# A change to a kernel

A Trainium2 kernel in Tile. Each change is traced through the code before it is run; then its result is given, and at the end why.

## The inputs

From the reference program:

~~~python
D_MODEL = 1024
BATCH = 1
SEQ = 512
DEPTH = 1
CHUNK = 64
Q_BLOCK = 128
NORM_EPS = 1e-5
POOL_WIDTH = D_MODEL // 2
POOL_WINDOWS = (2, 4, 8, 16)
POOL_GROUPS = len(POOL_WINDOWS)
POOL_GROUP_DIM = POOL_WIDTH // POOL_GROUPS
DIFF_HEADS = 4
DIFF_HEAD_DIM = 64
DIFF_V_DIM = 2 * DIFF_HEAD_DIM
DIFF_WIDTH = DIFF_HEADS * DIFF_V_DIM
QK_WIDTH = DIFF_HEADS * 2 * DIFF_HEAD_DIM
MIX_WIDTH = POOL_WIDTH + DIFF_WIDTH
IN_WIDTH = POOL_WIDTH + 2 * QK_WIDTH + DIFF_WIDTH
ROT_DIM = DIFF_HEAD_DIM // 4
ROPE_THETA = 500000.0
MEM_LEN = 256
X_HEADS = 4
X_HEAD_DIM = D_MODEL // X_HEADS
N_EXPERTS = 32
TOP_K = 4
D_EXPERT = D_MODEL
SWIGLU_ALPHA = 1.702
SWIGLU_LIMIT = 7.0
EXPERT_BLOCK = 128
HEAD_DIM = 64
RWKV_HEADS = 12
RWKV_WIDTH = RWKV_HEADS * HEAD_DIM
DECAY_LORA = 64
ICLR_LORA = 64
GATE_LORA = 128
ATTN_GROUPS = ((128, 1), (512, 4), (2048, 16))
HEADS_PER_GROUP = 4
ATTN_HEADS = HEADS_PER_GROUP * len(ATTN_GROUPS)
ATTN_WIDTH = ATTN_HEADS * HEAD_DIM
ATTN_BLOCK = 128
def setup_inputs(seed=0):
    out = dict(first_inputs(seed))
    for name, value in second_inputs(seed + 1).items():
        if name != "x":
            out[name + "_2"] = value
    return out
def setup_inputs(seed=0):
    import zlib
    import numpy as np
    out = dict(_drawn_inputs(seed))
    spreads = {}
    factors = {'lambda_k2': 5.774,
     'xattn_norm_g': 8.0,
     'mem_norm_g': 6.171,
     'b_gu': 32.221,
     'b_down': 35.615,
     'g_post_mix_2': 3.784,
     'w2_2': 8.0,
     'lnx_w_2': 4.282,
     'lnx_b_2': 8.0,
     'g_pre_ffn_2': 2.891,
     'g_post_ffn_2': 3.934,
     'ffn_norm_g': 4.378,
     'b_router': 6.622}
    for name, (base, spread) in spreads.items():
        noise = np.random.default_rng([zlib.crc32(name.encode()), seed]).standard_normal(out[name].shape)
        drawn = base * np.exp(spread * noise) if base else spread * noise
        out[name] = __import__('jax').numpy.asarray(drawn.astype(out[name].dtype))
    for name, factor in factors.items():
        out[name] = (out[name] * factor).astype(out[name].dtype)
    return out
~~~

## The kernel

This version passes the check below. Parts that the changes do not touch are left out, as marked.

~~~python
import math
from contextlib import ExitStack
import ml_dtypes
import numpy as np
import concourse.bass as bass
import concourse.tile as tile
from concourse import mybir
from concourse.masks import make_identity
F32 = mybir.dt.float32
F32R = mybir.dt.float32r
BF16 = mybir.dt.bfloat16
I32 = mybir.dt.int32
# ... lines 13 to 18 left out
S = 512
D = 1024
NT = 4
KD = 8
# ... lines 23 to 49 left out
NVEC = _o
# ... lines 51 to 55 left out
def _consts():
    parts = []
    off = 0
    def add(name, a):
# ... lines 60 to 63 left out
        parts.append(a)
    one = np.ones((128, 1), np.float32)
# ... lines 66 to 70 left out
    ang = np.arange(S, dtype=np.float32)[:, None] * inv2[None]
# ... lines 72 to 92 left out
def _masks():
# ... lines 94 to 96 left out
    for b in range(4):
        d = pb[b][:, None] - perm[None, :]
        parts.append(np.where((d >= 0) & (d <= 128), 0.0, NEG))
    d = pb[0][:, None] - pb[0][None, :]
    parts.append(np.where(d >= 0, 0.0, NEG))
    parts.append(np.where((d >= 0) & (d % 16 == 0), 0.0, NEG))
    return np.concatenate(parts, axis=1).astype(ml_dtypes.bfloat16)
CONST = _consts()
def pack(i):
# ... lines 106 to 109 left out
    o["mem"] = g["mem"][0]
    o["vecs"] = np.ascontiguousarray(np.concatenate([_cols(g[n]) for n, _ in _VECS], axis=1))
# ... lines 112 to 115 left out
    o["w_pin"] = _wT(w[:, :512])
    o["w_qkv"] = _wN(w[:, 512:])
    o["w_pool"] = np.ascontiguousarray(g["w_pool"][0].transpose(1, 0, 2)).reshape(128, 512)
# ... lines 119 to 142 left out
    o["w_gab"] = _wT(c(4864, 2048))
    o["w2"] = g["w2_2"][0]
    o["a2"] = g["a2_2"][0]
    o["g2"] = g["g2_2"][0]
    o["w_a"] = _wT(g["w_a_2"][0])
    o["w_b"] = _wT(g["w_b_2"][0], 512)
    o["w_out2"] = _wN(g["w_out_2"][0])
    w = g["w_ffn_in_2"][0].reshape(8, 128, 2, 22, 128)
    o["w_fi"] = np.ascontiguousarray(w.transpose(3, 2, 1, 0, 4)).reshape(44, 128, 1024)
    o["w_fo"] = _wN(g["w_ffn_out_2"][0])
    o["b_ada"] = g["b_ada_2"].reshape(1, 6144)
    o["consts"] = CONST
    o["masks"] = _masks()
    return o
class Fill:
    def __init__(self, *gens):
        self.gens, self.debt = list(gens), 0.0
    def add(self, gen):
        self.gens.append(gen)
    def __call__(self, us):
        self.debt += us
        while self.debt > 0 and self.gens:
            try:
                self.debt -= next(self.gens[0])
            except StopIteration:
                self.gens.pop(0)
        if not self.gens:
            self.debt = 0.0
    def flush(self):
        while self.gens:
            self(1e6)
        self.debt = 0.0
def run(gen):
    for _ in gen:
        pass
class K:
    def __init__(self, tc, I, out, ctx):
        self.tc, self.nc, self.I, self.out, self.ctx = tc, tc.nc, I, out, ctx
        self.const = ctx.enter_context(tc.tile_pool(name="const", bufs=1))
        self.res = ctx.enter_context(tc.tile_pool(name="res", bufs=1))
        self.vecs = self.const.tile([128, NVEC], F32, name="vecs")
        self.ident = self.const.tile([128, 128], F32, name="ident")
        self.ones = self.const.tile([128, 512], F32, name="ones")
        self.xres = self.res.tile([128, NT, D], F32, name="xres")
        self.psp = ctx.enter_context(tc.tile_pool(name="psp", bufs=8, space=PSUM))
        self.dp = ctx.enter_context(tc.tile_pool(name="dp", bufs=1, space=DRAM))
        self.bg = None
        self.later = []
        self.active = []
    def pool(self, c, name, **kw):
        return c.enter_context(self.tc.tile_pool(name=name, bufs=1, reuse_waits="tile", **kw))
    def pools(self, c, tag, t, raw, hl, wide=1024):
        self.b_t, self.b_raw, self.b_hl, self.wide = t, raw, hl, wide
        self.wp = self.pool(c, "wp" + tag)
        self.tp = self.pool(c, "tp" + tag)
        self.mp = self.pool(c, "mp" + tag)
    def t(self, name, dt=F32, n=512):
        return self.tp.tile([128, 512], dt, tag="t", name=name, bufs=self.b_t)[:, :n]
    def bank(self):
        return self.psp.tile([128, 512], F32, tag="ps", name="ps")
    def small(self, name, shape, dt=F32, bufs=2):
        return self.mp.tile(shape, dt, tag=name, name=name, bufs=bufs)
    def load_consts(self):
# ... lines 206 to 216 stand in the diff
        self.nc.scalar.dma_start(out=t, in_=self.I["consts"][:, o:o + w])
        return t
    def vec(self, name, j=0, n=1):
        o, w = VEC[name]
        return self.vecs[:, o + j:o + j + n]
    def weight(self, ap, n=None):
        nc = self.nc
        n = n or self.wide
        raw = self.wp.tile([128, self.wide], F32, tag="wraw", name="wraw", bufs=self.b_raw)
        nc.sync.dma_start(out=raw[:, :n], in_=ap)
        hi = self.wp.tile([128, self.wide], F32R, tag="whi", name="whi", bufs=self.b_hl)
        lo = self.wp.tile([128, self.wide], F32R, tag="wlo", name="wlo", bufs=self.b_hl)
        nc.scalar.copy(hi[:, :n], raw[:, :n])
        nc.vector.tensor_tensor(out=lo[:, :n], in0=raw[:, :n], in1=hi[:, :n], op=ALU.subtract)
        return hi, lo
    def weights(self, aps, n=None, ahead=1):
        q, i = [], 0
        for j in range(len(aps)):
            while i < len(aps) and i <= j + ahead:
                q.append(self.weight(aps[i], n))
                i += 1
            if self.bg is not None:
                self.bg(1.0)
            yield q.pop(0)
    def after(self, f):
        self.later.append(f)
    def run_later(self):
        fs, self.later = self.later, []
        for f in fs:
            f()
    def start(self, gen):
        self.active.append(gen)
        self.advance(gen)
    def advance(self, gen):
        try:
            next(gen)
        except StopIteration:
            self.active.remove(gen)
    def step(self):
        for gen in list(self.active):
            self.advance(gen)
    def drain(self):
        while self.active:
            self.step()
    def mm3(self, ps, a, b, first, last):
        nc = self.nc
        ah, al = a
        bh, bl = b
        nc.tensor.matmul(ps, ah, bh, start=first, stop=False)
        nc.tensor.matmul(ps, ah, bl, start=False, stop=False)
        nc.tensor.matmul(ps, al, bh, start=False, stop=last)
    def gemm_T(self, wchunks, x, kk, ntok, evac, width=128, ahead=1):
        j = 0
        n = kk * width
        for hi, lo in self.weights(wchunks, n, ahead):
            for f in range(width // 128):
                ps = self.bank()
                for k in range(kk):
                    c = slice(k * width + f * 128, k * width + f * 128 + 128)
                    self.mm3(ps[:, :ntok], (hi[:, c], lo[:, c]), (x[0](k), x[1](k)), k == 0, k == kk - 1)
                    if k % 2 == 1 and k < kk - 1:
                        yield 6 * ntok / 2400
                self.run_later()
                evac(j, ps[:, :ntok])
                j += 1
                yield 6 * ntok / 2400
    def gemm_N(self, wchunks, x, ntt, evac, n=512, kk=2, tail=1, ahead=1):
        nc = self.nc
        pss = [self.bank() for _ in range(ntt)]
        nch = len(wchunks)
        held = []
        def part(c, hi, lo, tt):
            ts = slice(tt * 128, tt * 128 + 128)
            for k in range(kk):
                g = c * kk + k
                ks = slice(k * n, k * n + n)
                self.mm3(pss[tt][:, :n], (x[0](g)[:, ts], x[1](g)[:, ts]), (hi[:, ks], lo[:, ks]),
                         g == 0, g == nch * kk - 1)
        for c, (hi, lo) in enumerate(self.weights(wchunks, kk * n, ahead)):
            if c < nch - tail:
# ... lines 297 to 299 left out
                self.run_later()
            else:
                held.append((c, hi, lo))
        for tt in range(ntt):
            for c, hi, lo in held:
                part(c, hi, lo, tt)
            self.run_later()
            self.step()
            evac(tt, pss[tt][:, :n])
# ... lines 309 to 322 left out
    def rstd(self, ss, eps):
        nc = self.nc
        r = self.small("rstd", [128, 1], F32, 8)
        nc.gpsimd.tensor_scalar(out=r, in0=ss[:, 0:1], scalar1=ss[:, 1:2], scalar2=1.0 / D, op0=ALU.add, op1=ALU.mult)
        nc.gpsimd.tensor_scalar_add(out=r, in0=r, scalar1=float(eps))
        nc.gpsimd.tensor_tensor(out=r, in0=r, in1=self.mhalf[:, 0:1], op=ALU.pow)
        return r
    def norm(self, xs, tt, eps, ev, ss=None):
        if ss is None:
            ss = self.sums()
            for hf in range(2):
                self.square(ss, hf, xs[hf])
        r = self.rstd(ss, eps)
        yield
        yield from self.turn([(xs, self.scale(r))], tt, ev)
    def scale(self, r):
        dg = self.t("dg", n=128)
        self.nc.vector.tensor_scalar_mul(out=dg, in0=self.ident, scalar1=r)
        return dg
    def turn(self, terms, tt, ev):
        pss = []
        for kq in range(2):
            ps = self.bank()
            for k in range(4):
                c = slice(k * 128, k * 128 + 128)
                for i, (xs, dg) in enumerate(terms):
                    self.nc.tensor.matmul(ps[:, c], xs[kq][:, c], dg, start=i == 0, stop=i == len(terms) - 1)
            pss.append(ps)
        yield
        yield from ev(tt, pss)
    def halves(self, pool, nt, tag="h"):
        hi = [pool.tile([128, 4, nt * 128], F32R, tag=tag, name="hh", bufs=4) for _ in range(2)]
        lo = [pool.tile([128, 4, nt * 128], F32R, tag=tag, name="hl", bufs=4) for _ in range(2)]
        return hi, lo, (lambda k: hi[k // 4][:, k % 4, :], lambda k: lo[k // 4][:, k % 4, :])
    def evac_norm(self, hi, lo, a, b=None):
        nc = self.nc
        def f(tt, pss):
            ts = slice(tt * 128, tt * 128 + 128)
            ks = []
            for kq, ps in enumerate(pss):
                t = self.t("nf").rearrange("p (k t) -> p k t", k=4)
                bc = lambda v: v[:, kq * 4:kq * 4 + 4].unsqueeze(2).to_broadcast([128, 4, 128])
                nc.vector.tensor_tensor(out=t, in0=ps.rearrange("p (k t) -> p k t", k=4), in1=bc(a), op=ALU.mult)
                if b is not None:
                    nc.gpsimd.tensor_tensor(out=t, in0=t, in1=bc(b), op=ALU.add)
                nc.scalar.copy(hi[kq][:, :, ts], t)
                ks.append(t)
            yield
            for kq, t in enumerate(ks):
                nc.vector.tensor_tensor(out=lo[kq][:, :, ts], in0=t, in1=hi[kq][:, :, ts], op=ALU.subtract)
        return f
    def x_half(self, tt, hf):
        return self.xres[:, tt, hf * 512:(hf + 1) * 512]
    def x_halves(self, tt):
        return [self.x_half(tt, hf) for hf in range(2)]
    def add_res(self, tt, ps, c0, n=512):
        x = self.xres[:, tt, c0:c0 + n]
        self.nc.vector.tensor_tensor(out=x, in0=x, in1=ps, op=ALU.add)
    def phase1(self):
        nc, tc, I = self.nc, self.tc, self.I
        p = self.mp
        mixh, mixl = {}, {}
        c1 = ExitStack()
        hp = self.pool(c1, "hA")
        invf = self.cst(p, "invf")
        rcnt = self.cst(hp, "rcnt")
        hi, lo, h = self.halves(hp, NT)
        ev = self.evac_norm(hi, lo, self.vec("attn_norm_g", 0, 8))
# ... lines 391 to 404 stand in the diff
            nc.scalar.copy(u[:, 16:], ps)
            cur = u
            lead = 16
            for st in range(g + 1):
                sh = 1 << st
                nx = hp.tile([128, 16 + S], F32, tag="pw", name="pw", bufs=2)
                lead = lead - sh
                nc.vector.tensor_tensor(out=nx[:, 16 - lead:], in0=cur[:, 16 - lead:],
                                        in1=cur[:, 16 - lead - sh:16 + S - sh], op=ALU.add)
                cur = nx
            w = 2 << g
            mx = self.t("pm")
            nc.vector.scalar_tensor_tensor(out=mx, in0=cur[:, 16:], scalar=1.0 / w, in1=u[:, 16:],
                                           op0=ALU.mult, op1=ALU.subtract)
            t16 = hp.tile([128, 16], F32, tag="pt", name="pt", bufs=2)
            nc.vector.tensor_tensor(out=t16, in0=cur[:, 16:32], in1=rcnt[:, g * 16:(g + 1) * 16], op=ALU.mult)
            nc.vector.tensor_tensor(out=mx[:, :16], in0=t16, in1=u[:, 16:32], op=ALU.subtract)
            def product():
                ps2 = self.bank()
                nc.tensor.matmul(ps2, wpool[:, g * 128:(g + 1) * 128], mx, start=True, stop=True)
# ... lines 425 to 431 stand in the diff
        nc.vector.tensor_copy(posf, pos)
        ang = p.tile([128, NT, 8], F32, name="ang")
        nc.vector.tensor_tensor(out=ang, in0=posf.unsqueeze(2).to_broadcast([128, NT, 8]),
                                in1=invf.unsqueeze(1).to_broadcast([128, NT, 8]), op=ALU.mult)
        cos, sin = self.sincos(p, ang, [128, NT, 8])
        def rope(x):
            for tt in range(NT):
                v = x[tt].rearrange("p (m d) -> p m d", m=8)
                x1, x2 = v[:, :, 0:8], v[:, :, 8:16]
                cb = cos[:, tt, :].unsqueeze(1).to_broadcast([128, 8, 8])
                sb = sin[:, tt, :].unsqueeze(1).to_broadcast([128, 8, 8])
                a = [p.tile([128, 8, 8], F32, tag=f"ro{i}", name=f"ro{i}", bufs=2) for i in range(4)]
                nc.vector.tensor_tensor(out=a[0], in0=x1, in1=cb, op=ALU.mult)
                nc.vector.tensor_tensor(out=a[1], in0=x2, in1=sb, op=ALU.mult)
                nc.vector.tensor_tensor(out=a[2], in0=x2, in1=cb, op=ALU.mult)
                nc.vector.tensor_tensor(out=a[3], in0=x1, in1=sb, op=ALU.mult)
                nc.vector.tensor_tensor(out=x1, in0=a[0], in1=a[1], op=ALU.subtract)
                nc.vector.tensor_tensor(out=x2, in0=a[2], in1=a[3], op=ALU.add)
        q, kk, v = ([self.t(n) for _ in range(NT)] for n in ("q", "kk", "v"))
        def qkv(j, dst):
            run(self.gemm_N([I["w_qkv"][j, c] for c in range(4)], h, NT, lambda tt, ps: nc.scalar.copy(dst[tt], ps)))
        qkv(0, q)
        qkv(1, kk)
        rope(q)
        qkv(2, v)
        rope(kk)
        memn = []
        for tt in range(2):
            ss = self.sums()
            memn.append([self.t("memn") for _ in range(2)])
            for hf in range(2):
                self.square(ss, hf, memt[tt][:, hf * 512:hf * 512 + 512])
            r = self.rstd(ss, 1e-5)
            for hf in range(2):
                nc.scalar.activation(out=memn[tt][hf], in_=memt[tt][:, hf * 512:hf * 512 + 512], func=AF.Copy, scale=r)
        c1.close()
        c2 = ExitStack()
        ap = self.pool(c2, "atA")
        at = lambda name, n=512: ap.tile([128, 512], F32, tag="at", name=name, bufs=16)[:, :n]
        mhi, mlo, m = self.halves(ap, 2, "m")
        qT, kT = [], []
        for t, dst, sc in ((q, qT, 0.125), (kk, kT, 1.0)):
            for hh in range(4):
                ps = self.bank()
                for tt in range(NT):
                    nc.tensor.transpose(ps[:, tt * 128:(tt + 1) * 128], t[tt][:, hh * 128:(hh + 1) * 128], self.ident)
                d = self.t("qkT")
                if sc != 1.0:
                    nc.scalar.mul(d, ps, sc)
                else:
                    nc.scalar.copy(d, ps)
                dst.append(d)
        ev = self.evac_norm(mhi, mlo, self.vec("mem_norm_g", 0, 8))
        for tt in range(2):
            self.start(self.turn([(memn[tt], self.ident)], tt, ev))
        self.drain()
        self.ckT = [self.t("ckT") for _ in range(4)]
        self.cv = [[self.t("cv") for _ in range(2)] for _ in range(2)]
        def kv():
            yield from self.gemm_T([I["w_ck"][j] for j in range(8)], m, KD, M,
                                   lambda j, ps: nc.scalar.copy(self.ckT[j // 2][:, (j % 2) * M:(j % 2) * M + M], ps))
            for j in range(2):
                yield from self.gemm_N([I["w_cv"][j, c] for c in range(4)], m, 2,
# ... lines 495 to 508 left out
        nc.tensor.matmul(psl[:, 0:1], self.ones[0:1, 0:128], nl, start=True, stop=True)
# ... lines 510 to 513 left out
        def scores(hh, qb):
            n = (qb + 1) * 128
            es, rs = [], []
            for m_ in range(2):
# ... lines 518 to 528 left out
                es.append(e)
                rs.append(sm)
# ... lines 531 to 536 left out
        def turned(avs):
            aT = []
            for kb in range(4):
# ... lines 540 to 544 left out
                aT.append(t)
            return aT
        def values(hh, aT):
            po = self.bank()
            ss = p.tile([128, NT], F32, tag="dss", name="dss", bufs=2)
            for qb in range(4):
                qs = slice(qb * 128, qb * 128 + 128)
# ... lines 552 to 554 left out
            for qb in range(4):
                qs = slice(qb * 128, qb * 128 + 128)
# ... lines 557 to 564 left out
        def out(hh, o):
            ps = self.bank()
            for qb in range(4):
                qs = slice(qb * 128, qb * 128 + 128)
# ... lines 569 to 572 left out
        ss = [self.sums() for _ in range(NT)]
# ... lines 574 to 576 left out
        fill = Fill(kv(), self.gemm_N([I["w_out"][0, c] for c in range(4)], mix, NT, first))
        prev = None
        for hh in range(5):
            avs = []
            for qb in range(4):
                if hh < 4:
                    avs.append(scores(hh, qb))
# ... lines 584 to 596 left out
        hp = self.pool(c3, "hB")
        hi, lo, h = self.halves(hp, NT)
# ... lines 599 to 603 left out
        run(self.gemm_N([I["w_out"][1, c] for c in range(4)], mix, NT, last, tail=3))
        self.drain()
# ... lines 606 to 630 left out
    def phase2(self, cx, ox, c3, h):
        nc, I = self.nc, self.I
# ... lines 633 to 642 left out
        qgen = self.gemm_T([I["w_cq"][j] for j in range(8)], h, KD, S, evac)
        q = Fill(qgen)
        def scores(hh):
            es = [self.t("ce") for _ in range(2)]
# ... lines 647 to 660 left out
        def turned(es):
            pT = []
            for mt in range(2):
# ... lines 664 to 669 left out
                pT.append(t)
# ... lines 671 to 680 left out
        co = Fill(self.gemm_N([I["w_co"][0, c] for c in range(4)], o, NT, lambda tt, ps: self.add_res(tt, ps, 0)))
# ... lines 682 to 696 left out
        run(self.gemm_N([I["w_co"][1, c] for c in range(4)], o, NT, lambda tt, ps: self.start(self.route(tt, ps)), tail=3))
        self.drain()
        cx.close()
        self.route_end()
    def route_begin(self):
        nc, I = self.nc, self.I
# ... lines 703 to 705 left out
        self.xg = [xp.tile([128, D], F32, name=f"xg{j}") for j in range(3)]
# ... lines 707 to 720 left out
        r["bd"] = p.tile([32, D], F32, name="bd")
        nc.scalar.dma_start(out=r["bd"], in_=I["b_down"])
        r["gb"] = [self.t("gb") for _ in range(2)]
# ... lines 724 to 729 left out
        self.h3d = self.dp.tile([S, D], F32, name="h3d")
# ... lines 731 to 735 left out
    def route(self, tt, ps):
# ... lines 737 to 745 left out
        xT = [self.t("rxT") for _ in range(2)]
# ... lines 747 to 757 left out
        for k in range(KD):
            nc.tensor.matmul(pl, xT[k // 4][:, (k % 4) * 128:(k % 4) * 128 + 128], r["wr"][:, k, :], start=k == 0, stop=k == KD - 1)
# ... lines 760 to 786 left out
        for t2 in range(tt):
            nc.tensor.matmul(pr, self.ones[:, 0:128], r["mask"][:, t2], start=False, stop=t2 == tt - 1)
# ... lines 789 to 819 left out
    def gather(self, e):
        self.nc.gpsimd.indirect_dma_start(
            out=self.xg[e % 3], out_offset=None, in_=self.h3d[:, :],
            in_offset=bass.IndirectOffsetOnAxis(ap=self.tok_i[:, e:e + 1], axis=0),
            bounds_check=S - 1, oob_is_err=False)
    def route_rest(self):
# ... lines 826 to 828 left out
        for tt in range(NT):
            nc.tensor.matmul(pc, self.ones[:, 0:128], r["mask"][:, tt], start=tt == 0, stop=tt == NT - 1)
        cmax = p.tile([128, 1], F32, name="cmax")
        nc.vector.tensor_reduce(out=cmax, in_=pc, axis=AX.X, op=ALU.max)
        nc.vector.tensor_copy(self.cmax_i, cmax)
        gd = p.tile([128, NT, E], F32, name="gd")
        G = r["V"][:, :, :, 1, :]
        ovm = p.tile([128, NT, 4], F32, name="ovm")
        nc.vector.tensor_scalar(out=ovm, in0=r["rk"], scalar1=127.5, scalar2=None, op0=ALU.is_gt)
        for tt in range(NT):
            nc.vector.tensor_reduce(out=gd[:, tt], in_=G[:, tt].rearrange("p k e -> p e k"), axis=AX.X, op=ALU.add)
        pt = self.bank()
        for tt in range(NT):
            nc.tensor.transpose(pt[0:E, tt * 128:(tt + 1) * 128], gd[:, tt], self.ident)
        gT = self.t("gT")[0:E]
        nc.scalar.copy(gT, pt[0:E])
        for tt in range(NT):
            nc.vector.tensor_tensor(out=G[:, tt], in0=G[:, tt], in1=ovm[:, tt].unsqueeze(2).to_broadcast([128, 4, E]), op=ALU.mult)
            nc.vector.tensor_reduce(out=self.gov[:, tt], in_=G[:, tt].rearrange("p k e -> p e k"), axis=AX.X, op=ALU.add)
        for tt in range(NT):
            for hf in range(2):
                ps = self.bank()
                nc.tensor.matmul(ps, gT[:, tt * 128:(tt + 1) * 128], r["bd"][:, hf * 512:hf * 512 + 512], start=True, stop=True)
                self.add_res(tt, ps, hf * 512)
        self.cr.close()
    def ada(self):
        nc, I = self.nc, self.I
        p = self.mp
        c2 = p.tile([128, KD], F32, name="c2")
        nc.scalar.dma_start(out=c2, in_=I["c2"])
        cs = p.tile([128, KD], F32, name="cs")
        nc.scalar.activation(out=cs, in_=c2, func=AF.Silu)
        self.mod = self.const.tile([128, 48], F32, name="mod")
        self.gg = [[self.const.tile([128, 512], F32, name=f"gg{a}{b}") for b in range(2)] for a in range(2)]
        return self.ada_steps(cs)
    def ada_steps(self, cs):
        nc, I = self.nc, self.I
        p = self.mp
        for cc in range(6):
            acc = p.tile([128, 1024], F32, tag="acc", name="acc", bufs=1)
            for k in range(KD):
                raw = p.tile([128, 1024], F32, tag="araw", name="araw", bufs=2)
                nc.sync.dma_start(out=raw, in_=I["w_ada"][cc, k])
                if k == 0:
                    nc.gpsimd.tensor_scalar_mul(out=acc, in0=raw, scalar1=cs[:, 0:1])
                else:
                    nc.scalar.mul(raw, raw, cs[:, k:k + 1])
                    nc.gpsimd.tensor_tensor(out=acc, in0=acc, in1=raw, op=ALU.add)
                yield 1.0
            ps = self.bank()
            for j in range(8):
                nc.tensor.matmul(ps[:, j:j + 1], acc[:, j * 128:(j + 1) * 128], self.ones[:, 0:1], start=True, stop=True)
            nc.vector.tensor_tensor(out=self.mod[:, cc * 8:(cc + 1) * 8], in0=ps[:, 0:8], in1=self.vec("b_ada_2", cc * 8, 8), op=ALU.add)
            if cc % 3 == 2:
                a = cc // 3
                for hf in range(2):
                    br = self.t("brow")[0:1]
                    c0 = cc * 1024 + hf * 512
                    nc.scalar.dma_start(out=br, in_=I["b_ada"][:, c0:c0 + 512])
                    ps = self.bank()
                    nc.tensor.matmul(ps, self.ones[:, 0:128], acc[:, hf * 512:hf * 512 + 512], start=True, stop=False)
                    nc.tensor.matmul(ps, self.ones[0:1, 0:128], br, start=False, stop=True)
                    gp = self.t("gp")
                    nc.scalar.dma_start(out=gp, in_=I["rows"][2 + a, hf * 512:(hf + 1) * 512].partition_broadcast(128))
                    nc.vector.tensor_tensor(out=self.gg[a][hf], in0=ps, in1=gp, op=ALU.mult)
            yield 1.0
# ... lines 895 to 901 stand in the diff
            self.route_rest()
    def overflow(self, cnt):
        nc, tc, I = self.nc, self.tc, self.I
        xd = self.dp.tile([KD, 128, S], F32, name="ovx")
        hd = self.dp.tile([KD, 128, S], F32, name="ovh")
        with tc.If(cnt > 128), ExitStack() as c:
            p = self.pool(c, "ov")
            new = lambda name: p.tile([128, 512], F32, tag="ov", name=name, bufs=13)
            for tt in range(NT):
                for b in range(2):
                    x, xT = new("ovr"), new("ovt")
                    nc.sync.dma_start(out=x, in_=self.h3d[tt * 128:(tt + 1) * 128, b * 512:b * 512 + 512])
                    ps = self.bank()
                    for k in range(4):
                        nc.tensor.transpose(ps[:, k * 128:(k + 1) * 128], x[:, k * 128:(k + 1) * 128], self.ident)
                    nc.scalar.copy(xT, ps)
                    nc.sync.dma_start(out=xd[b * 4:b * 4 + 4, :, tt * 128:(tt + 1) * 128].rearrange("k p t -> p k t"),
                                      in_=xT.rearrange("p (k t) -> p k t", k=4))
            with tc.For_i(0, E, 1) as e:
                g = p.tile([128, NT], F32, name="ovg")
                nc.vector.tensor_copy(g.unsqueeze(2), self.gov[:, :, bass.ds(e, 1)])
                def product(src, x, bias=None):
                    pss = [[self.bank() for _ in range(2)] for _ in range(NT)]
                    for k in range(KD):
                        xk = new("ovk")
                        nc.sync.dma_start(out=xk, in_=x[k])
                        for j in range(2):
                            w = new("ovw")
                            c = (k % 2) * 1024 + j * 512
                            nc.sync.dma_start(out=w, in_=src(k // 2)[:, c:c + 512])
                            for tt in range(NT):
                                nc.tensor.matmul(pss[tt][j], xk[:, tt * 128:(tt + 1) * 128], w, start=k == 0,
                                                 stop=bias is None and k == KD - 1)
                    for j in range(2 if bias is not None else 0):
                        br = new("ovb")[0:1]
                        nc.sync.dma_start(out=br, in_=I["b_gu"][bass.ds(e, 1), bias + j * 512:bias + j * 512 + 512])
                        for tt in range(NT):
                            nc.tensor.matmul(pss[tt][j], self.ones[0:1, 0:128], br, start=False, stop=True)
                    return pss
                for half in range(2):
                    pss = product(lambda c: I["w_gu"][bass.ds(e, 1), half, c].squeeze(0), xd, half * 1024)
                    hs = []
                    for tt in range(NT):
                        a, u, hb = new("ova"), new("ovu"), new("ovhb")
                        nc.vector.tensor_scalar_min(out=a, in0=pss[tt][0], scalar1=7.0)
                        nc.vector.tensor_scalar(out=u, in0=pss[tt][1], scalar1=7.0, scalar2=-7.0, op0=ALU.min, op1=ALU.max)
                        nc.scalar.activation(out=a, in_=a, func=AF.Silu, scale=1.702)
                        nc.vector.scalar_tensor_tensor(out=hb, in0=u, scalar=1.0, in1=a, op0=ALU.add, op1=ALU.mult)
                        hs.append(hb)
                    for k in range(4):
                        ps = self.bank()
                        for tt in range(NT):
                            nc.tensor.transpose(ps[:, tt * 128:(tt + 1) * 128], hs[tt][:, k * 128:(k + 1) * 128], self.ident)
                        hT = new("ovhT")
                        nc.scalar.mul(hT, ps, 1.0 / 1.702)
                        nc.sync.dma_start(out=hd[half * 4 + k], in_=hT)
                pss = product(lambda c: I["w_down"][bass.ds(e, 1), c].squeeze(0), hd)
                for tt in range(NT):
                    for j in range(2):
                        x = self.x_half(tt, j)
                        nc.vector.scalar_tensor_tensor(out=x, in0=pss[tt][j], scalar=g[:, tt:tt + 1], in1=x, op0=ALU.mult, op1=ALU.add)
    def moe_bias(self, xp):
        nc, I = self.nc, self.I
        bhl = xp.tile([64, 2 * D], F32R, name="bhl")
        for c in range(4):
            cs = slice(c * 512, c * 512 + 512)
# ... lines 968 to 979 left out
    def phase4(self):
        nc, tc, I = self.nc, self.tc, self.I
        p = self.mp
        def xT(e):
            x = self.xg[e % 3]
            hi = [self.t("xTh", F32R) for _ in range(2)]
            lo = [self.t("xTl", F32R) for _ in range(2)]
# ... lines 987 to 992 left out
        def product(pss, weights, x, last=False):
            for c, (hi, lo) in enumerate(weights):
                hi = hi.rearrange("p (k g c) -> p k g c", k=2, g=2)
                lo = lo.rearrange("p (k g c) -> p k g c", k=2, g=2)
                for k in range(2):
                    kk = 2 * c + k
                    xs = slice((kk % 4) * 128, (kk % 4) * 128 + 128)
                    a = (x[0][kk // 4][:, xs], x[1][kk // 4][:, xs])
                    for g, ps in enumerate(pss):
                        nc.tensor.matmul(ps, a[0], hi[:, k, g], start=kk == 0, stop=False)
                        nc.tensor.matmul(ps, a[0], lo[:, k, g], start=False, stop=False)
                    for g, ps in enumerate(pss):
                        nc.tensor.matmul(ps, a[1], hi[:, k, g], start=False, stop=last and kk == 7)
                self.step()
                if c == 1:
                    self.run_later()
        def gu(e, x, half):
            pss = [self.bank(), self.bank()]
            product(pss, self.weights([I["w_gu"][e, half, c] for c in range(4)]), x)
            for g, ps in enumerate(pss):
                self.bias_mm(ps, e, half * 1024 + g * 512)
            g_, u_, h = self.t("g_"), self.t("u_"), self.t("hb")
            nc.vector.tensor_scalar_min(out=g_, in0=pss[0], scalar1=7.0)
            nc.vector.tensor_scalar(out=u_, in0=pss[1], scalar1=7.0, scalar2=-7.0, op0=ALU.min, op1=ALU.max)
# ... lines 1017 to 1026 left out
        def down(e, hts, w=None):
            py = [self.bank(), self.bank()]
            w = w or self.weights([I["w_down"][e, c] for c in range(4)])
# ... lines 1030 to 1033 left out
            for g in range(2):
# ... lines 1035 to 1043 left out
                ys.append((hi, lo))
            return oneh, ys
        def to_tokens(ps, rows, tt, g, start=True):
# ... lines 1047 to 1060 left out
        def last_rows(rows):
            gb = [self.t("fgb") for _ in range(2)]
# ... lines 1063 to 1080 left out
        for e in range(E):
            hA = gu(e, xs[e], 0)
            if e == 0:
                cnt = nc.values_load(self.cmax_i[0:1, 0:1], min_val=0, max_val=S)
# ... lines 1085 to 1092 left out
            if e > 0:
# ... lines 1094 to 1096 left out
                rows.append(down(e - 1, ht))
# ... lines 1098 to 1100 left out
        w = self.weights([I["w_down"][E - 1, c] for c in range(4)], ahead=2)
        first = next(w)
        self.drain()
# ... lines 1104 to 1108 left out
        next(g)
        rows.append(down(E - 1, last, again()))
        run(g)
# ... lines 1112 to 1116 left out
    def mod_cols(self, gname, shift, scale):
        nc = self.nc
        a = self.small("modA", [128, KD], F32, 2)
# ... lines 1120 to 1122 left out
    def combine(self, ev):
# ... lines 1124 to 1127 left out
        def chain(tt):
            pin = self.tc.keep_in_program_order
            for i in range(2):
                pin(nc.gpsimd.tensor_scalar(out=m[:, tt, i:i + 1], in0=s[:, tt, i, 0:1], scalar1=s[:, tt, i, 1:2], scalar2=1.0 / D,
# ... lines 1132 to 1137 left out
        for tt in range(NT):
            self.start(chain(tt))
        self.drain()
        nc.gpsimd.tensor_tensor(out=r[:, :, 0], in0=m[:, :, 0], in1=self.mhalf, op=ALU.pow)
        return r
    def rwkv_prep(self, h, sp, fill):
        nc, tc, I = self.nc, self.tc, self.I
# ... lines 1145 to 1160 left out
        nc.scalar.dma_start(out=wa2[0:64], in_=I["w2"])
# ... lines 1162 to 1184 left out
        gemm = Fill(self.gemm_T([I["w_sh"][j] for j in range(20)], h, KD, S, shift_evac))
# ... lines 1186 to 1190 left out
        def take(f):
            used.append(f)
# ... lines 1193 to 1200 left out
        def lora(q):
            fs = slice(q * 128, q * 128 + 128)
# ... lines 1203 to 1241 left out
        def operands(q, kk):
# ... lines 1243 to 1257 left out
            for h2 in range(2):
                r = slice(64 * h2, 64 * h2 + 64)
# ... lines 1260 to 1287 left out
        def products(q, AR, BK):
# ... lines 1289 to 1293 left out
            for h2 in range(2):
                own = slice(64 * h2, 64 * h2 + 64)
                oth = slice(64 - 64 * h2, 128 - 64 * h2)
                nc.gpsimd.tensor_copy(AM4[own, :, h2], AR4[own, :, 0, :])
                for b in range(2):
# ... lines 1299 to 1304 left out
                    cs = slice(b * 4, b * 4 + 4)
                    bc = lambda m, r: m[r].unsqueeze(1).to_broadcast([m[r].shape[0], 4, 64])
                    nc.vector.tensor_tensor(out=MR4[:, cs, h2], in0=p4[:, :, 1, :], in1=bc(incl, slice(0, 128)), op=ALU.mult)
                    nc.vector.tensor_tensor(out=AM4[oth, cs, h2], in0=p4[oth, :, 0, :], in1=bc(strict, oth), op=ALU.mult)
                    nc.vector.tensor_tensor(out=NT3[own, cs], in0=p4[own, :, 0, :], in1=bc(strict, own), op=ALU.mult)
            for h2 in range(2):
                own = slice(64 * h2, 64 * h2 + 64)
# ... lines 1312 to 1339 left out
    def rwkv_inverse(self, sp):
# ... lines 1341 to 1380 left out
        def both(a, x):
            ps = self.bank()
            for h2 in range(2):
                own = slice(64 * h2, 64 * h2 + 64)
                for c in range(8):
                    cs = slice(c * 64, c * 64 + 64)
# ... lines 1387 to 1391 left out
        for q in range(7):
# ... lines 1393 to 1403 left out
            if q + 2 < 6:
                nxt.append(load(q + 2))
            prev = (Uq, w)
            yield 3.0
    def rwkv_chain(self, sp):
# ... lines 1409 to 1424 left out
        heads = [(hd, hd // 2, slice(64 * (hd % 2), 64 * (hd % 2) + 64), slice(hd // 2 * 64, hd // 2 * 64 + 64),
                  slice(hd * 64, hd * 64 + 64)) for hd in range(12)]
        nxt = load(0)
        for c in range(8):
# ... lines 1429 to 1436 left out
            for hd, q, own, qs, hs in heads:
                nc.tensor.matmul(psR[own, qs], AM[:, hs], X[:, hs], start=True, stop=True)
# ... lines 1439 to 1445 left out
            for hd, q, own, qs, hs in heads:
# ... lines 1447 to 1451 left out
            if c < 7:
                psN = self.bank()
                for hd, q, own, qs, hs in heads:
                    nc.tensor.matmul(psN[own, qs], BK[:, hs], X[:, hs], start=True, stop=True)
                nc.vector.tensor_tensor(out=S1, in0=pd, in1=psN[:, :384].rearrange("p (q t) -> p q t", q=6), op=ALU.add)
            psY = self.bank()
            for hd, q, own, qs, hs in heads:
                o = psY[own, qs]
                nc.tensor.matmul(o, S0[own, q, :], R[own, q, :], start=True, stop=False)
                nc.tensor.matmul(o, X[:, hs], MR[:, hs], start=False, stop=True)
            half, cc = c // 4, c % 4
            for d in range(3):
                if cc == 0:
                    self.Y[half, d] = self.t("Y")
                y = self.Y[half, d].rearrange("p (q t) -> p q t", q=2)
                nc.scalar.copy(y[:, :, cc * 64:cc * 64 + 64], psY[:, d * 128:d * 128 + 128].rearrange("p (q t) -> p q t", q=2))
            yield c, 0.3
    def rwkv_out(self, half):
        nc = self.nc
        hs = slice(half * 256, half * 256 + 256)
        ld = []
        for d in range(3):
            g, bv = self.t("og"), self.t("obv")
            for t, src in ((g, self.dG), (bv, self.dBV)):
                nc.sync.dma_start(out=t.rearrange("p (q t) -> p q t", q=2), in_=src[2 * d:2 * d + 2, :, hs].rearrange("q p t -> p q t"))
            Y = self.Y[half, d]
# ... lines 1478 to 1482 left out
            ld.append((g, bv, sq, Y))
            yield 1.0
        ps = self.bank()
# ... lines 1486 to 1491 left out
        for d in range(3):
# ... lines 1493 to 1495 left out
            for j in range(2):
                q, js = 2 * d + j, slice(j * 256, j * 256 + 256)
# ... lines 1498 to 1501 left out
    def attn_qk(self, h, qp, sp):
        nc, I = self.nc, self.I
# ... lines 1504 to 1521 left out
        return self.gemm_T([I["w_qk2"][j] for j in range(12)], h, KD, S, evac)
    def attn_v(self, h):
        nc, I = self.nc, self.I
        self.dVv = self.dp.tile([S, 768], F32, name="dVv")
# ... lines 1526 to 1531 left out
        yield from self.gemm_N([I["w_v2a"][0, c] for c in range(4)], h, NT, v_evac(0, 512), ahead=0)
        yield from self.gemm_N([I["w_v2b"][0, c] for c in range(2)], h, NT, v_evac(512, 256), n=256, kk=4, ahead=0)
    def attn(self, sp, ap):
# ... lines 1535 to 1539 left out
        for b in range(4):
# ... lines 1541 to 1543 left out
            v.append(vt)
        self.ao = ([], [])
        yield 2.0
        def scores(j, b):
            s1, s2 = self.bank(), self.bank()
            bs = slice(b * 128, b * 128 + 128)
            def score(o, hd, ks):
                r = slice((hd % 2) * 64, (hd % 2) * 64 + 64)
                nc.tensor.matmul(o, self.qkT[hd // 2][r, bs], self.qkT[6 + hd // 2][r, ks], start=True, stop=True)
            score(s1, j, slice(0, 512))
# ... lines 1554 to 1577 left out
        def values(j, pT):
# ... lines 1579 to 1583 left out
            for g in range(2):
                hd = 4 * (g + 1) + j
                for b in range(4):
                    bs = slice(b * 128, b * 128 + 128)
                    nc.tensor.matmul(o[:, bs], v[b][:, hd * 64:hd * 64 + 64], pT[4 + g][:, bs], start=False, stop=g == 1 and b == 3)
            if j % 2 == 1:
# ... lines 1590 to 1594 left out
                self.ao[0].append(hi)
                self.ao[1].append(lo)
        s1, s2, pe = [], [], {}
        def step(j, b):
            if s2:
                jb, *a = s2.pop()
                pe.setdefault(jb, []).append(weigh(*a))
            if s1:
                jb, *a = s1.pop()
                s2.append((jb, *exps(*a)))
            if b < 4 and j < 4:
                s1.append((j, *scores(j, b)))
        step(0, 0)
        yield 1.6
        for j in range(4):
# ... lines 1610 to 1617 left out
            for kt in range(6):
                pT.append(turned(pe[j], kt))
# ... lines 1620 to 1628 left out
    def post_norm(self, tt, y0, ps, gg, ss, out=None):
# ... lines 1630 to 1641 left out
    def stage_p(self):
        nc, tc, I = self.nc, self.tc, self.I
# ... lines 1644 to 1648 left out
        hp = self.pool(ch, "hP", side="right")
        hi, lo, h = self.halves(hp, NT)
        a, b = self.mod_cols("g_pre_mix_2", 0, 1)
        r = self.combine(self.evac_norm(hi, lo, a, b))
        vgen = Fill(self.attn_v(h))
# ... lines 1654 to 1656 left out
        for tt in range(NT):
# ... lines 1658 to 1660 left out
        with ExitStack() as c2:
# ... lines 1662 to 1667 left out
            gates = self.gemm_T([I["w_gab"][j] for j in range(16)], h, KD, S, gevac, ahead=2)
            f = Fill(self.attn_qk(h, qp, sp), gates)
# ... lines 1670 to 1674 left out
            self.run_later()
# ... lines 1676 to 1682 left out
        with ExitStack() as c2:
            sp = self.pool(c2, "spC")
            cm, ca = ExitStack(), ExitStack()
            def rest():
                yield from gates
                self.run_later()
# ... lines 1689 to 1691 left out
            f, fo = Fill(rest()), Fill()
# ... lines 1693 to 1710 left out
        with ExitStack() as c2:
# ... lines 1712 to 1714 left out
            run(self.gemm_T([I["w_b"][0], I["w_b"][1]], ao, 2, S, bevac, 512))
            ym = [[yp.tile([128, 512], F32R, tag="ym", name="ym", bufs=12) for _ in range(6)] for _ in range(2)]
            for q in range(6):
                for half in range(2):
                    hs = slice(half * 256, half * 256 + 256)
                    self.split(ym[0][q][:, hs], ym[1][q][:, hs], self.Y[half, q // 2][:, (q % 2) * 256:(q % 2) * 256 + 256])
# ... lines 1721 to 1728 left out
            run(self.gemm_T([I["w_a"][j] for j in range(8)], (lambda k: ym[0][k], lambda k: ym[1][k]), 6, S, aevac))
            cy.close()
            ca.close()
            ys, ss = {}, [self.sums() for _ in range(NT)]
# ... lines 1733 to 1735 left out
            run(self.gemm_N([I["w_out2"][0, k] for k in range(4)], m, NT, first))
            cf = ExitStack()
            hp = self.pool(cf, "hF", side="right")
            hi, lo, h = self.halves(hp, NT)
# ... lines 1740 to 1744 left out
            run(self.gemm_N([I["w_out2"][1, k] for k in range(4)], m, NT, lambda tt, ps: self.start(last(tt, ps)), tail=4))
            self.drain()
        c.close()
        return cf, h
    def stage_f(self, cf, h):
        nc, I = self.nc, self.I
        with ExitStack() as c:
# ... lines 1752 to 1754 left out
            def evac(j, ps):
                if j % 2 == 0:
                    t = ap.tile([128, 512], F32, name=f"act{j // 2}")
                    nc.scalar.activation(out=t, in_=ps, func=AF.Silu)
                    act.append(t)
                else:
                    nc.vector.tensor_tensor(out=act[-1], in0=act[-1], in1=ps, op=ALU.mult)
            run(self.gemm_T([I["w_fi"][j] for j in range(44)], h, KD, S, evac))
            cf.close()
            ys, ss = {}, [self.sums() for _ in range(NT)]
# ... lines 1765 to 1773 left out
            for j in range(2):
# ... lines 1775 to 1780 left out
                run(self.gemm_N([I["w_fo"][j, k] for k in range(11)], x, NT, last, tail=2 if j else 1))
            self.drain()
# ... lines 1783 to 1789 left out
def kernel(**inputs):
# ... lines 1791 to 1793 left out
    arrays, I = {}, {}
# ... lines 1795 to 1797 left out
        I[name] = nc.dram_tensor("in_" + name, a.shape, mybir.dt.from_np(a.dtype), kind="ExternalInput").ap()
    out = nc.dram_tensor("out_0", (S, D), F32, kind="ExternalOutput").ap()
# ... lines 1800 to 1802 left out
    return r.results[0]["out_0"].reshape(1, S, D)
~~~

## The check

Each version is built for the chip and then run in the instruction-level simulator with its race detector on. The run must end, and the outputs must be finite and agree with the reference within bounds. A version can fail by a data race, a semaphore race, a deadlock, NaN or inf, wrong values, a read of memory that it has not written, or a refusal by the build. The simulator fills memory that was never written with NaN and refuses most reads of bytes that still belong to an earlier tile. Tile gives a tile its slot at its first write; tiles of one tag take their slots in the order in which the code first writes them, while other ready work may be reordered; a deadlock over slots is found when the kernel is built.

## Change 1, to the kernel above

~~~diff
--- before.py
+++ after.py
@@ -206,11 +206,15 @@
         nc = self.nc
         for tt in range(NT):
             nc.sync.dma_start(out=self.xres[:, tt, :], in_=self.I["x"][tt * 128:(tt + 1) * 128, :])
-        nc.scalar.dma_start(out=self.vecs, in_=self.I["vecs"])
+            if tt == 0:
+                nc.scalar.dma_start(out=self.vecs, in_=self.I["vecs"])
+        nc.vector.memset(self.ones, 1.0)
         make_identity(nc, self.ident)
-        nc.vector.memset(self.ones, 1.0)
         self.mhalf = self.const.tile([128, NT], F32, name="mhalf")
         nc.gpsimd.memset(self.mhalf, -0.5)
+        ps = self.bank()
+        for _ in range(8):
+            nc.tensor.matmul(ps, self.ones[:, 0:128], self.ones, start=True, stop=True)
     def cst(self, pool, name):
         o, w = CF[name]
         t = pool.tile([128, w], F32, name="c_" + name)
@@ -391,14 +395,7 @@
         for tt in range(NT):
             self.start(self.norm(self.x_halves(tt), tt, 1e-5, ev))
             self.step()
-        self.drain()
-        memt = []
-        for tt in range(2):
-            t = hp.tile([128, D], F32, name=f"mem{tt}")
-            nc.scalar.dma_start(out=t, in_=I["mem"][tt * 128:(tt + 1) * 128, :])
-            memt.append(t)
         wpool = self.t("wpool")
-        nc.scalar.dma_start(out=wpool, in_=I["w_pool"])
         def pool_evac(g, ps):
             u = hp.tile([128, 16 + S], F32, tag="pu", name="pu", bufs=2)
             nc.gpsimd.memset(u[:, :16], 0.0)
@@ -425,7 +422,31 @@
                 mixh[g], mixl[g] = self.t("mixh", F32R), self.t("mixl", F32R)
                 self.split(mixh[g], mixl[g], ps2, self.vec("pool_scale", g))
             self.after(product)
-        run(self.gemm_T([I["w_pin"][j] for j in range(4)], h, KD, S, pool_evac))
+        def early():
+            ws = self.weights([I["w_pin"][j] for j in range(4)], ahead=2)
+            for jj in (0, 2):
+                w2 = [next(ws), next(ws)]
+                pss = [self.bank(), self.bank()]
+                for half in range(2):
+                    hs = slice(half * 256, half * 256 + 256)
+                    for j in range(2):
+                        wh, wl = w2[j]
+                        for k in range(KD):
+                            c = slice(k * 128, k * 128 + 128)
+                            self.mm3(pss[j][:, hs], (wh[:, c], wl[:, c]), (h[0](k)[:, hs], h[1](k)[:, hs]), k == 0, k == KD - 1)
+                        if half == 0:
+                            self.run_later()
+                    self.drain()
+                for j in range(2):
+                    pool_evac(jj + j, pss[j])
+        early()
+        self.bg = Fill(self.ada())
+        memt = []
+        for tt in range(2):
+            t = hp.tile([128, D], F32, name=f"mem{tt}")
+            nc.scalar.dma_start(out=t, in_=I["mem"][tt * 128:(tt + 1) * 128, :])
+            memt.append(t)
+        nc.scalar.dma_start(out=wpool, in_=I["w_pool"])
         pos = p.tile([128, NT], I32, name="pos")
         nc.scalar.dma_start(out=pos, in_=I["pos"])
         posf = p.tile([128, NT], F32, name="posf")
@@ -895,7 +916,6 @@
     def stage_a(self):
         with ExitStack() as c:
             self.pools(c, "A", 28, 4, 3)
-            self.bg = Fill(self.ada())
             self.phase2(*self.phase1())
             self.bg.flush()
             self.bg = None
~~~

### Trace

1. The hunks, in the diff's order.
 - `load_consts`: the `vecs` DMA on the scalar queue moves inside the `xres` loop at tt == 0. The memset of `ones` moves before `make_identity`. One PSUM tile of tag `ps` is taken and eight matmuls write it.
 - `phase1`, first part: `self.drain()`, the two `mem{tt}` loads and the `w_pool` load leave this place. `wpool = self.t("wpool")` stays.
 - `phase1`, second part: `run(self.gemm_T(...))` becomes `early()`, with weights at `ahead=2`, two banks per pair and two column halves of 256. The `bg` fill, the `mem` loads and the `w_pool` load follow it.
 - `stage_a`: the `self.bg = Fill(self.ada())` line goes.

2. Warm-up matmuls. `self.ones` is [128, 512] F32 and is written by `nc.vector.memset(self.ones, 1.0)` above the first matmul. The stationary operand is 128 columns wide. The output of 512 fp32 fills exactly one 2 KiB bank, which is legal for TensorE into PSUM. Each matmul has `start=True`, so nothing old is added. `ps` is never read, so its slot frees after the eighth write. `psp` is built in `__init__`. This place closes.

3. `vecs` and `ident`. `vecs` is still written before `self.vec("attn_norm_g", 0, 8)` is read in `phase1`. It is an independent DMA whose wait comes from the tile dependency. `ident` is read first by `scale`, long after `make_identity`. No removed line here carried an explicit wait.

4. Question: does `early` read `h` before it is written, with the first `drain` gone? One `norm` generator goes as follows: advance 1 does squares and `rstd`; advance 2 does `scale` and the matmuls of `turn`; advance 3 does the mult and `nc.scalar.copy(hi...)`; advance 4 does the `lo` subtract and ends.
 - Loop tt=0: g0 reaches 1, then 2 by `step`.
 - tt=1: g1 reaches 1; the step takes g0 to 3 and g1 to 2.
 - tt=2: g2 reaches 1; the step ends g0 (4), takes g1 to 3 and g2 to 2.
 - tt=3: g3 reaches 1; the step ends g1, takes g2 to 3 and g3 to 2.
 After the loop, token tiles 0 and 1 have both `hi` and `lo`. Half 0 reads `[:, 0:256]`, which is tiles 0 and 1 exactly. The `self.drain()` at the end of half 0 stands before half 1, which reads 256:512. The stagger is exact and the suspicion closes on that `drain`.

5. PSUM groups in `early`. For bank `pss[0]`, half 0 is one whole group of 8 k-steps on columns 0:256, then half 1 opens a group on 256:512. The Trainium skill's PSUM page says that a `first_mm` clears the written bits of the whole bank but leaves the data. The half 0 sums are complete by then and nothing adds to them again. `pss[1]` is another bank. No two groups of one bank are open together, so the values hold.

6. Bank count. At the start of `early` g3 may hold 2 banks, while `pss` takes 2. In the second pair `product` takes one more each, at most two. That stays within 8, and all of those have consumers that do not wait on `pss`.

7. Weights slots. `pools(c, "A", 28, 4, 3)` gives `whi` and `wlo` 3 slots each and raw 4. The first `next(ws)` loads weights 0, 1, 2. The second has j=1, so i=3 passes `i <= j + ahead` and loads weight 3, the fourth tile of 3 slots, before any matmul on weight 0 stands in the code. Question: is that a deadlock? Weight 3's first write waits for the release of weight 0, which waits for its matmuls in halves 0 and 1. Those need `h` and banks, and never weight 3. The norm work left for g2 and g3 uses other tags. Since ready work may pass the blocked copy, there is no cycle. The cost is time only, as far as the printed rules go.

8. `bg`. During `early`, `self.bg` is None from `__init__`, and `weights` tests `if self.bg is not None`. `self.ada()` later runs with `self.mp` already set by `pools`. Its first use is after its own creation, and `self.bg.flush()` still follows. The move is harmless. `memt` is read only in the `memn` loop, after its new loads.

9. `wpool`. Who writes it, and who reads it first? The only write is `nc.scalar.dma_start(out=wpool, in_=I["w_pool"])`, now after the call `early()`. The reader is `nc.tensor.matmul(ps2, wpool[:, g * 128:(g + 1) * 128], mx, ...)` inside `product`, deferred by `self.after(product)`. By hand:
 - jj=0: half 0 calls `run_later` after j=0 and j=1 with an empty list. After both halves, `pool_evac(0)` and `pool_evac(1)` run and the list holds two products.
 - jj=2: half 0, j=0: after its 24 matmuls `if half == 0: self.run_later()` runs both products. These matmuls read `wpool` columns 0:128 and 128:256.
 - j=1 and half 1 run nothing further. `pool_evac(2)` and `pool_evac(3)` leave two products, run later inside `qkv(0, q)`, after the load.
 So products 0 and 1 are issued to the trace before the one write of `wpool`.

10. Could anything order the load first? Dependencies follow the order of the code: a read recorded before any write has no producer, and the later DMA becomes a write after that read, which holds the DMA behind the matmul. Reordering therefore cannot help. `self.t("wpool")` alone writes nothing and gives no slot. In the old code the load stood before `run(self.gemm_T(...))`, so every product followed it. Nothing printed between `wpool = self.t("wpool")` and `early()` writes it.

11. Weighing. The stagger of `h`, the split banks and the fourth weight tile hold. The read of `wpool` by products 0 and 1 is certain on every schedule, since it is fixed by the order of the code. The bytes are either unwritten or belong to an earlier tile. The kernel is expected to fail as a read of memory that was never written. A refusal by the build, or a cycle between the slot-giving write and the earlier read, is the less likely form of the same fault.

Verdict before the run: it reads memory that it has not written, or goes out of bounds (chance of passing: 3 in 100).

### Result

The version read memory that it had not written, or went out of bounds.

~~~text
RuntimeError: Attempt to read data for sbuf tensor wpool_217 (id: 43) accessed memory that's uninitialized
~~~

## Trying a fix

Step 9 found this fault: `wpool_217` in the message is the tile from `self.t("wpool")`, read by products 0 and 1 before the moved load. The `w_pool` load must precede `early()` in the code; directly before the call is the latest simple place.

~~~diff
--- before.py
+++ after.py
@@ -440,4 +440,5 @@
                 for j in range(2):
                     pool_evac(jj + j, pss[j])
+        nc.scalar.dma_start(out=wpool, in_=I["w_pool"])
         early()
         self.bg = Fill(self.ada())
@@ -447,5 +448,4 @@
             nc.scalar.dma_start(out=t, in_=I["mem"][tt * 128:(tt + 1) * 128, :])
             memt.append(t)
-        nc.scalar.dma_start(out=wpool, in_=I["w_pool"])
         pos = p.tile([128, NT], I32, name="pos")
         nc.scalar.dma_start(out=pos, in_=I["pos"])
~~~

With the load recorded before `early()`, all four products become reads after a write and wait for it. The tile takes its slot of tag `t` earlier, one of 28, while only the last norm work is open. The `mem` loads and `bg` stay late. A remaining risk is the fourth weight tile over three slots, or a later fault hidden by this one; both look unlikely. Chance of passing: 88 in 100.

The patched version passed the check.

The run confirms that the patched version passes the check; it was not run on a chip. The patch cures the fault and gives up only the deferral of the `w_pool` load past `early()`. Directly before the call is not the latest place that works by the code: a load at the start of the jj = 2 pass, under `if jj == 2:`, would also precede the first non-empty `run_later` (not run). The two edits were tested only together.

## Why change 1 failed

The deciding rule comes from the language: Tile derives dependencies from accesses in code order, so a load written after a read can only be held behind it. Before the change, the load stood ahead of `run(self.gemm_T(...))`, and each product had a producer to wait for.

A chip would be harmed (not run): products 0 and 1 would multiply by whatever bytes the slot held, so `mixh` and `mixl` of groups 0 and 1 would be wrong.

The trace in hindsight. The trace's forecast was right. Step 9 decided it, by following the deferred products through both passes of `early`; step 10 closed the escape through reordering.

The deciding counts hold: 8 k-steps of 3 matmuls give 24, three weight pairs come with the first `next(ws)` and the fourth with the second, and g0 and g1 have finished when `early` begins.

The patched version keeps the staggered `h`, the split banks and the fourth weight tile in 3 slots. Its pass settles the doubts of steps 4 and 5 in the simulator, and the slot cycle of step 7 at the build. Step 9 placed products 2 and 3 in `qkv(0, q)`, for which the printed `self.run_later()` calls of `gemm_N` suffice.

To carry over. When a load is moved past a call that runs queued closures, list every closure that reads the tile and find the first call, here `run_later`, that emits one of them; the load that fills the tile must stand before that point in the code.
